# Two-layer transformer trunk with adaptive modulation, feed-forward, convolution and latent attention

A Trainium2 kernel in Tile, and a series of changes to it. Each change is traced through the code, then its result is given.

The kernel builds a list of jobs and issues them in order under `tc.manual_schedule()`, with semaphores generated from the tracked reads and writes of tiles. `Weights` streams raw weights by DMA into three `raw` slots and splits each piece but those for `ada` into a high and a low F32R tile, with five slots each; `mm3` and `mm3x` multiply such pairs with three matmuls. Matmul outputs go to six `mm` and two `sm` PSUM banks and are evacuated by ScalarE and VectorE, with some elementwise work on GpSimd. Attention runs as a pipeline over eight heads: `A` transposes q and k, `B` computes scores and exponentials, `C` transposes the probabilities and `Dv` multiplies by the values, each in a later `att` step for the same head. The residual `h` stays in SBUF, and modulation vectors in `mods`, but for the first two of layer 0, are computed by interleaved `ada` jobs whose finishing work is deferred through `pend`.

## The inputs

The reference program's inputs, by name, type and shape:

~~~text
x: float32 [1, 256, 1024]
c: float32 [1, 1024]
ctx: float32 [1, 256, 1024]
c_ctx: float32 [1024]
w_ada: float32 [2, 1024, 9216]
b_ada: float32 [2, 9216]
g_ffn1: float32 [2, 1024]
w_ffn1_in: float32 [2, 1024, 5632]
w_ffn1_out: float32 [2, 2816, 1024]
g_mix: float32 [2, 1024]
w_mix_in: float32 [2, 1024, 1952]
g_q_lat: float32 [2, 384]
w_q_up: float32 [2, 384, 768]
g_kv_lat: float32 [2, 256]
w_kv_up: float32 [2, 256, 1024]
g_q_head: float32 [2, 96]
g_k_head: float32 [2, 96]
g_sgu: float32 [2, 4, 64]
w_spatial: float32 [2, 4, 128, 128]
b_spatial: float32 [2, 4, 128]
w_conv: float32 [2, 3, 256]
g_out: float32 [2, 1024]
w_mix_out: float32 [2, 1024, 1024]
g_ffn2: float32 [2, 1024]
w_ffn2_in: float32 [2, 1024, 5632]
w_ffn2_out: float32 [2, 2816, 1024]
~~~

## The kernel

This version passes the check below. Parts that the changes do not touch are left out, as marked.

~~~python
from contextlib import ExitStack
import concourse.bass as bass
import concourse.tile as tile
from concourse import mybir
from concourse._compat import with_exitstack
from concourse.masks import make_identity
F32 = mybir.dt.float32
F32R = mybir.dt.float32r
AF = mybir.ActivationFunctionType
ALU = mybir.AluOpType
AX = mybir.AxisListType
PSUM = bass.MemoryType.PSUM
L = 2
D = 1024
DK = 8
NLAT = 256
NTOK = 512
DFF = 2816
NPAIR = 22
EPS = 1e-6
H = 8
NOPE = 64
ROPE = 32
QK = 96
VD = 64
QL = 384
KVL = 256
QSCALE = QK ** -0.5
LAT = slice(0, 256)
CTX = slice(256, 512)
RAWB = 3
RAWN = 2048
SUBB = 5
SUBN = 1024
VECS = [("b_ada", 72), ("g_ffn1", 8), ("g_mix", 8), ("g_ffn2", 8), ("g_q_lat", 3), ("g_kv_lat", 2),
        ("g_out", 8), ("w_conv", 6), ("gqn", 1), ("gkn", 1), ("b_sp", 4)]
VOFF = {}
# ... lines 38 to 41 left out
NVEC = _o
ROWS = [("gq_pe", 32), ("gq_pp", 32), ("gk_pe", 32), ("gk_pp", 32), ("g_sgu", 256)]
ROFF = {}
# ... lines 45 to 48 left out
NROW = _o
class Weights:
# ... lines 51 to 71 left out
    def pump(self, preps=None):
        nc = self.nc
        go = True
        left = preps if preps is not None else (0 if self.hold else 1 << 30)
        while go:
            go = False
            while self.dma_i < len(self.raws) and self.dma_i < self.raw_pref + RAWB:
                raw = self.raws[self.dma_i]
                t = self.pool.tile([128, RAWN], F32, tag="raw", name="raw", bufs=RAWB)
                nc.sync.dma_start(out=t[:, 0:raw["n"]], in_=raw["ap"])
                self.raw_t[self.dma_i] = t
                self.dma_i += 1
                go = True
            while left > 0 and self.prep_i < len(self.subs) and self.prep_i < self.sub_pref + SUBB:
                r, (off, n, gains) = self.subs[self.prep_i]
                if r >= self.dma_i:
                    break
                left -= 1
                eng = nc.gpsimd if self.low == "g" or (self.low == "a" and self.prep_i % 2) else nc.vector
                t = self.raw_t[r]
                hi = self.pool.tile([128, SUBN], F32R, tag="whi", name="whi", bufs=SUBB)
                lo = self.pool.tile([128, SUBN], F32R, tag="wlo", name="wlo", bufs=SUBB)
                step = n // len(gains)
                for i, g in enumerate(gains):
                    a, b = i * step, (i + 1) * step
                    src = t[:, off + a:off + b]
                    if g is None:
                        nc.scalar.activation(hi[:, a:b], src, AF.Copy)
                        eng.tensor_tensor(lo[:, a:b], src, hi[:, a:b].bitcast(F32), ALU.subtract)
                    else:
                        nc.scalar.activation(hi[:, a:b], src, AF.Copy, scale=g())
                        nc.vector.scalar_tensor_tensor(
                            lo[:, a:b], src, g(), hi[:, a:b].bitcast(F32), ALU.mult, ALU.subtract)
                self.sub_t[self.prep_i] = (hi, lo)
                self.prep_i += 1
                self.raw_left[r] -= 1
                if self.raw_left[r] == 0:
                    self._raw_done(r)
                go = True
    def _raw_done(self, r):
        self.raw_fin[r] = True
        while self.raw_pref < len(self.raws) and self.raw_fin[self.raw_pref]:
            self.raw_pref += 1
    def take(self):
        self.pump()
        i = self.use_i
        self.use_i += 1
        if i not in self.sub_t:
            self.pump(i + 1 - self.prep_i)
        assert i in self.sub_t, f"weight {i} of {len(self.subs)} is not prepared"
        hi, lo = self.sub_t.pop(i)
        return i, hi, lo
    def done(self, i):
        self.sub_fin[i] = True
        while self.sub_pref < len(self.subs) and self.sub_fin[self.sub_pref]:
            self.sub_pref += 1
        self.pump()
# ... lines 129 to 134 left out
    def done_raw(self, r):
        self._raw_done(r)
        self.pump()
@with_exitstack
def hybrid_trunk_kernel(ctx: ExitStack, tc: tile.TileContext, io: dict, out: bass.AP):
    nc = tc.nc
    PE, ACT, DVE, SP = nc.tensor, nc.scalar, nc.vector, nc.sync
    cp = ctx.enter_context(tc.tile_pool(name="const", bufs=1))
    wp = ctx.enter_context(tc.tile_pool(name="w", bufs=1))
    hp = ctx.enter_context(tc.tile_pool(name="h", bufs=1))
    xp = ctx.enter_context(tc.tile_pool(name="x", bufs=1))
    tp = ctx.enter_context(tc.tile_pool(name="t", bufs=1))
    ps = ctx.enter_context(tc.tile_pool(name="ps", bufs=1, space=PSUM))
    ident = cp.tile([128, 128], F32, name="ident")
    ones = cp.tile([128, 128], F32, name="ones")
    epsc = cp.tile([128, 1], F32, name="epsc")
    scr = cp.tile([128, 1], F32, name="scr")
    cs = cp.tile([128, DK, 32], F32, name="cs")
    craw = cp.tile([128, DK, 2], F32, name="craw")
    vec = cp.tile([128, L, NVEC], F32, name="vec")
    trig = cp.tile([128, 2, 2, 32], F32, name="trig")
    mods = cp.tile([128, L, 9, DK, 2], F32, name="mods")
    amod = cp.tile([128, L, 3, DK, 2], F32, name="amod")
    qtab = cp.tile([128, 2, 2, 32], F32, name="qtab")
    ktab = cp.tile([128, 2, 2, 32], F32, name="ktab")
    gqk = cp.tile([128, 1], F32, name="gqk")
    h = hp.tile([128, DK, NTOK], F32, name="h")
    def vcol(l, name, j=0, n=1):
        o, _ = VOFF[name]
        return vec[:, l, o + j:o + j + n]
    def rowv(l, name):
        o, n = ROFF[name]
        return st["row"][:, o:o + n]
    def mm_bank():
        return ps.tile([128, 512], F32, tag="mm", name="mm", bufs=6)
    def tr_bank():
        return mm_bank()
    def sm_bank():
        return ps.tile([128, 512], F32, tag="sm", name="sm", bufs=2)
    def temp(n, tag, bufs=2, dt=F32):
        return tp.tile([128, n], dt, tag=tag, name=tag, bufs=bufs)
    def preload(func):
        ACT.activation(scr, ones[:, 0:1], func)
# ... lines 178 to 185 left out
    jobs = []
    def job(fn, specs=(), ada=False, lead=2):
        jobs.append((fn, list(specs), ada, lead))
    pend = []
    def ada_finish(l, c, sb):
        trb = sm_bank()
        for j in range(4):
# ... lines 193 to 206 left out
    def ada_tile(l, c, t):
        def fn(W):
            r, raw = W.take_raw()
            if t == 0:
                st["ada"] = sm_bank()
            bank = st["ada"]
            rv = raw[:, :].rearrange("p (k n) -> p k n", k=2)
            for g in range(4):
                kk, half = g // 2, g % 2
                PE.matmul(bank[32 * g:32 * g + 32, :], lhsT=cs[:, 2 * t + kk, :],
                          rhs=rv[:, kk, 512 * half:512 * half + 512],
                          start=(t == 0), stop=(t == 3), skip_group_check=True)
            W.done_raw(r)
            if t == 3:
                sb = temp(512, "sa", 2)
                ACT.activation(sb, bank, AF.Copy)
                pend.append(lambda: ada_finish(l, c, sb))
        return fn
    def ada_spec(l, c, t):
        return {"ap": io["w_ada"][9 * l + c - 2, :, 2048 * t:2048 * t + 2048], "n": 2048, "subs": []}
    ada_queue = []
    def ada_job(lead=2):
        if ada_queue:
            l, c, t = ada_queue.pop(0)
            job(ada_tile(l, c, t), [ada_spec(l, c, t)], ada=True, lead=lead)
    def stats(acc, sl, n):
        fin = stats_a(acc, sl, n)
        return fin()
    def stats_a(acc, sl, n):
        bank = sm_bank()
        nt = (sl.stop - sl.start) // 128
# ... lines 238 to 251 left out
    def bcast(dg):
        bank = sm_bank()
        PE.matmul(bank[:, 0:256], lhsT=ones, rhs=dg, start=True, stop=True)
        return bank
    def split_norm(src, dst_h, dst_l, rb, a, b=None, eng=None):
        eng = eng or DVE
        u = temp(256, "u", 3)
        DVE.scalar_tensor_tensor(u, src, a, rb, ALU.mult, ALU.mult)
        if b is None:
            ACT.activation(dst_h, u, AF.Copy)
            return lambda: eng.tensor_tensor(dst_l, u, dst_h.bitcast(F32), ALU.subtract)
        ACT.activation(dst_h, u, AF.Identity, bias=b)
        return lambda: eng.scalar_tensor_tensor(dst_l, u, b, dst_h.bitcast(F32), ALU.add, ALU.subtract)
    st["xh"] = xp.tile([128, DK, NTOK], F32R, name="xh")
    st["xl"] = xp.tile([128, DK, NTOK], F32R, name="xl")
    def mod_chunk(l, i, k, half, rb):
        s = 0 if half is LAT else 1
        return split_norm(h[:, k, half], st["xh"][:, k, half], st["xl"][:, k, half], rb,
                          amod[:, l, i, k, s:s + 1], mods[:, l, 3 * i, k, s:s + 1])
    def staggered(makers):
        last = None
        for m in makers:
            nxt = m()
            if last:
                last()
            last = nxt
            yield
        last()
        yield
    def mm3(bank, wh, wl, xh, xl, first, last):
        PE.matmul(bank, lhsT=wh, rhs=xh, start=first, stop=False)
        PE.matmul(bank, lhsT=wh, rhs=xl, start=False, stop=False)
        PE.matmul(bank, lhsT=wl, rhs=xh, start=False, stop=last)
    def mm3x(bank, xh, xl, wh, wl, first, last):
        PE.matmul(bank, lhsT=xh, rhs=wh, start=first, stop=False)
        PE.matmul(bank, lhsT=xh, rhs=wl, start=False, stop=False)
        PE.matmul(bank, lhsT=xl, rhs=wh, start=False, stop=last)
    def resid(l, gc, j, bank, half, first, last_use=False):
        s = 0 if half is LAT else 1
        w = slice(0, 256)
        src = bank[:, half] if bank.shape[1] == 512 and not isinstance(bank, tuple) else bank
        DVE.scalar_tensor_tensor(h[:, j, half], src, mods[:, l, gc, j, s:s + 1], h[:, j, half], ALU.mult, ALU.add)
        if last_use:
            return
        acc = st["acc"]
        if first:
            ACT.activation(acc[:, half], h[:, j, half], AF.Square)
        else:
            sq = temp(256, "sq", 2)
            ACT.activation(sq, h[:, j, half], AF.Square)
            DVE.tensor_tensor(acc[:, half], acc[:, half], sq, ALU.add)
    def new_acc():
        st["acc"] = tp.tile([128, NTOK], F32, tag="acc", name="acc", bufs=1)
# ... lines 305 to 316 left out
    def finish(gen):
        for _ in gen:
            pass
    def ffn(l, which, ntok, tail, first=None):
# ... lines 321 to 323 left out
        def in_spec(m):
            return wspec(wi[l, m], 2048, [1024, 1024])
        def half_mm(bank, sub, sl):
            _, wh, wl = sub
            for k in range(DK):
                mm3(bank[:, sl], wh[:, 128 * k:128 * k + 128], wl[:, 128 * k:128 * k + 128],
                    st["xh"][:, k, sl], st["xl"][:, k, sl], k == 0, k == DK - 1)
        def evac(m, ba, bb):
            n = ntok
            sa = temp(512, "sa", 2)
            ACT.activation(sa[:, 0:n], ba[:, 0:n], AF.Silu)
            DVE.tensor_tensor(sa[:, 0:n], sa[:, 0:n], bb[:, 0:n], ALU.mult)
            ACT.activation(st["gh"][:, m, 0:n], sa[:, 0:n], AF.Copy)
            DVE.tensor_tensor(st["gl"][:, m, 0:n], sa[:, 0:n], st["gh"][:, m, 0:n].bitcast(F32), ALU.subtract)
        def start(W):
            st["gpool"] = ExitStack()
            gp = st["gpool"].enter_context(tc.tile_pool(name=f"g{l}{which}", bufs=1))
            st["gh"] = gp.tile([128, NPAIR, ntok], F32R, name="gh")
            st["gl"] = gp.tile([128, NPAIR, ntok], F32R, name="gl")
        job(start)
        def first_two(W):
            c, cc = st.pop("lat_chain"), st.pop("ctx_chain")
            a0, b0, a1 = W.take(), W.take(), W.take()
            banks = [mm_bank() for _ in range(4)]
            def kmm(ks, sl):
                for k in ks:
                    for bank, (_, wh, wl) in zip(banks, (a0, b0, a1)):
# ... lines 351 to 398 left out
        def pair(m):
            def fn(W):
                ba, bb = mm_bank(), mm_bank()
                sl = slice(0, ntok)
                a = W.take()
                half_mm(ba, a, sl)
                W.done(a[0])
                b = W.take()
                half_mm(bb, b, sl)
                W.done(b[0])
                evac(m, ba, bb)
# ... lines 410 to 423 left out
        def out_spec(j):
            return [wspec(wo[l, j][:, 0:2048], 2048, [1024, 1024]), wspec(wo[l, j][:, 2048:2816], 768, [768])]
        def out_mm(bank, sub, k0, nk, sl, dst=None):
            _, wh, wl = sub
            dst = sl if dst is None else dst
# ... lines 429 to 432 left out
        def out_block(j):
            def fn(W):
                if j == 0:
                    new_acc()
                    preload(AF.Sqrt)
                bank = mm_bank()
                sl = slice(0, ntok)
                for k0, nk in ((0, 8), (8, 8), (16, 6)):
                    s = W.take()
                    out_mm(bank, s, k0, nk, sl)
                    W.done(s[0])
                resid(l, gc, j, bank, LAT, j == 0, not both)
                if both:
                    resid(l, gc, j, bank, CTX, j == 0)
                else:
                    SP.dma_start(out=out[:, j, :], in_=h[:, j, LAT])
# ... lines 449 to 459 left out
            def work(i):
                out_mm(bc, subs[i], *parts[i], CTX)
                W.done(subs[i][0])
# ... lines 463 to 469 left out
        def end(W):
            st.pop("gpool").close()
# ... lines 472 to 489 left out
    def mixing(l):
        full = l == 0
        nq = 4 if full else 2
        NQ = nq * 128
        P = {}
        def open_pools(W):
            P["es"] = ExitStack()
            P["per"] = P["es"].enter_context(tc.tile_pool(name=f"per{l}", bufs=1))
            P["es1"] = ExitStack()
            P["p1"] = P["es1"].enter_context(tc.tile_pool(name=f"pa{l}", bufs=1))
            per, p1 = P["per"], P["p1"]
            P["q_tok"] = per.tile([128, nq, H, QK], F32, name="q_tok")
            P["k_tok"] = per.tile([128, 4, H, QK], F32, name="k_tok")
            P["vh"] = per.tile([128, 4, 512], F32R, name="vh")
            P["vl"] = per.tile([128, 4, 512], F32R, name="vl")
            P["rqs"] = per.tile([128, nq, H], F32, name="rqs")
            st["row"] = per.tile([128, NROW], F32, name="row")
            SP.dma_start(out=st["row"], in_=io["row"][:, l])
            P["kvh"] = p1.tile([128, 2, NTOK], F32R, name="kvh")
            P["kvl"] = p1.tile([128, 2, NTOK], F32R, name="kvl")
            P["qlh"] = p1.tile([128, 3, NQ], F32R, name="qlh")
            P["qll"] = p1.tile([128, 3, NQ], F32R, name="qll")
            P["ltn"] = P["k_tok"][:, :, :, :].rearrange("p t h d -> p (t h d)")
            P["nltn"] = 0
            P["kpe"] = p1.tile([128, 4, ROPE], F32, name="kpe")
            P["guv"] = P["q_tok"][:, :, :, :].rearrange("p t h d -> p (t h d)")[:, 0:512 * nq] \
                .rearrange("p (t n) -> p t n", t=nq)
            P["vnh"] = p1.tile([128, nq, 256], F32R, name="vnh")
            P["vnl"] = p1.tile([128, nq, 256], F32R, name="vnl")
            P["stok"] = P["guv"][:, :, 0:256]
            P["cvo"] = p1.tile([128, 2, NQ], F32, name="cvo")
        job(open_pools)
        def mt(n, tag, bufs=2):
            return P["p1"].tile([128, n], F32, tag=tag, name=tag, bufs=bufs)
# ... lines 524 to 546 left out
        def lat_evac(banks, n, name, kpe_tiles=None):
# ... lines 548 to 560 left out
            P[name] = outs
        def lat_tr(name, tiles, nk, dh, dl):
            for o, t in zip(P.pop(name), tiles):
                bk = tr_bank()
# ... lines 565 to 616 left out
        def uv_evac(banks, tiles):
            for bk, t in zip(banks, tiles):
                ACT.activation(P["guv"][:, t], bk, AF.Gelu_apprx_tanh)
# ... lines 620 to 652 left out
        def conv_block(i):
            blk, kind = divmod(i, 3)
            def fn(W):
                s, wh, wl = W.take()
                bk = mm_bank()
                sl = slice(0, NQ)
                for k in range(DK):
                    mm3(bk[:, sl], wh[:, 128 * k:128 * k + 128], wl[:, 128 * k:128 * k + 128],
                        st["xh"][:, k, sl], st["xl"][:, k, sl], k == 0, k == DK - 1)
                W.done(s)
                ns = NQ // 256
                if kind == 0:
                    P["c_sb"] = temp(512, "sa", 2)
                    ACT.activation(P["c_sb"][:, sl], bk[:, sl], AF.Copy)
                elif kind == 1:
                    z = P["z"] = P["p1"].tile([128, 2, 258], F32, tag="z", name="z", bufs=1)
                    DVE.memset(z[:, :, 0:1], 0.0)
                    DVE.memset(z[:, :, 257:258], 0.0)
                    v3 = lambda a: a[:, sl].rearrange("p (s t) -> p s t", s=ns)
                    DVE.tensor_tensor(z[:, 0:ns, 1:257], v3(P["c_sb"]), v3(bk), ALU.mult)
                    y = P["y"] = mt(512, "vtmp", 2)
                    w3 = [vcol(l, "w_conv", 3 * blk + j) for j in range(3)]
                    DVE.tensor_scalar(v3(y), z[:, 0:ns, 0:256], w3[0], None, ALU.mult)
                    DVE.scalar_tensor_tensor(v3(y), z[:, 0:ns, 1:257], w3[1], v3(y), ALU.mult, ALU.add)
                    DVE.scalar_tensor_tensor(v3(y), z[:, 0:ns, 2:258], w3[2], v3(y), ALU.mult, ALU.add)
                else:
                    DVE.tensor_tensor(P["cvo"][:, blk], P["y"][:, sl], bk[:, sl], ALU.mult)
                    if blk == 0:
                        P["cacc"] = mt(512, "cacc", 1)
                        ACT.activation(P["cacc"][:, sl], P["cvo"][:, 0], AF.Square)
                    else:
                        sq = temp(512, "sa", 2)
                        ACT.activation(sq[:, sl], P["cvo"][:, 1], AF.Square)
                        DVE.tensor_tensor(P["cacc"][:, sl], P["cacc"][:, sl], sq[:, sl], ALU.add)
# ... lines 687 to 725 left out
        def halves():
            return (LAT, CTX) if full else (LAT,)
        def y_cv_stats(W):
            P["cdg"] = [stats(P["cacc"], s, 256) for s in halves()]
        def y_cv(W):
            yh, yl = st["xh"], st["xl"]
            for s, dg in zip(halves(), P["cdg"]):
# ... lines 733 to 740 left out
        def k_prep(W):
# ... lines 742 to 748 left out
            P["pss"] = per_t = P["per"].tile([128, 4], F32, name="pss")
# ... lines 750 to 752 left out
            kr = P["kr"] = P["p1"].tile([128, 4, ROPE], F32, name="kr")
# ... lines 754 to 764 left out
        def k_up(W):
            s, wh, wl = W.take()
            for t in range(4):
# ... lines 768 to 786 left out
                DVE.tensor_tensor(kt[:, :, NOPE:QK], P["kr"][:, t].unsqueeze(1).broadcast_to([128, H, ROPE]),
                                  rb.broadcast_to([128, H, ROPE]), ALU.mult)
        def v_up(W):
            s, wh, wl = W.take()
            for t in range(4):
# ... lines 792 to 800 left out
        def q_up(W):
            subs = [W.take() for _ in range(3)]
            for t in range(nq):
                bks = [mm_bank(), mm_bank()]
                ts_ = slice(128 * t, 128 * t + 128)
                for k in range(3):
                    i, wh, wl = subs[k]
                    for e in range(2):
                        wc = slice(384 * e, 384 * e + 384)
                        mm3x(bks[e][:, 0:384], P["qlh"][:, k, ts_], P["qll"][:, k, ts_], wh[:, wc], wl[:, wc],
                             k == 0, k == 2)
                    if t == nq - 1:
                        W.done(i)
                m = temp(8, "hm", 2)
                r = temp(8, "hr", 2)
                qt = P["q_tok"][:, t]
                for e in range(2):
                    sq = temp(512, "sa", 2)
                    ACT.activation(sq[:, 0:384], bks[e][:, 0:384], AF.Square)
                    ACT.activation(qt[:, 4 * e:4 * e + 4], bks[e][:, 0:384].rearrange("p (h d) -> p h d", h=4), AF.Copy)
                    DVE.tensor_reduce(m[:, 4 * e:4 * e + 4], sq[:, 0:384].rearrange("p (h d) -> p h d", h=4),
                                      AX.X, ALU.add)
                DVE.tensor_scalar(m, m, 1.0 / QK, EPS, ALU.mult, ALU.add)
                ACT.activation(m, m, AF.Sqrt)
                DVE.reciprocal(r, m)
                DVE.tensor_scalar(P["rqs"][:, t], r, QSCALE, None, ALU.mult)
                pe = qt[:, :, NOPE:QK]
                if t < 2:
                    t2 = mt(256, "qt2", 2)
# ... lines 830 to 835 left out
                    DVE.tensor_tensor(pe, pe, qtab[:, 0, t].unsqueeze(1).broadcast_to([128, H, ROPE]), ALU.mult)
                    DVE.tensor_tensor(pe, pe, t2[:, :].rearrange("p (h e) -> p h e", h=H), ALU.add)
                else:
                    DVE.tensor_tensor(pe, pe, rowv(l, "gq_pe").unsqueeze(1).broadcast_to([128, H, ROPE]), ALU.mult)
        job(y_sg)
        job(k_prep)
        job(k_up, ku_spec)
        job(y_cv_stats)
        job(q_up, qu_spec)
        job(v_up, vu_spec)
        job(y_cv)
        def close_p1(W):
            P.pop("es1").close()
            P["es2"] = ExitStack()
            P["p2"] = P["es2"].enter_context(tc.tile_pool(name=f"pb{l}", bufs=1))
            P["at"] = P["p2"].tile([128, 4, NQ], F32, name="at")
            new_acc()
            P["aacc"] = st["acc"][:, 0:NQ]
            preload(AF.Exp)
        job(close_p1)
        def A(n):
            p2 = P["p2"]
            res = []
            for nm, src, nt, g in (("q", P["q_tok"], nq, None), ("k", P["k_tok"], 4, gqk)):
                bk = tr_bank()
                for t in range(nt):
                    PE.transpose(bk[0:QK, 128 * t:128 * t + 128], src[:, t, n, :], ident)
                w = 128 * nt
                th = p2.tile([128, 512], F32R, tag=nm + "Th", name=nm + "Th", bufs=2)
                tl = p2.tile([128, 512], F32R, tag=nm + "Tl", name=nm + "Tl", bufs=2)
                if g is None:
                    ACT.activation(th[0:QK, 0:w], bk[0:QK, 0:w], AF.Copy)
                    DVE.tensor_tensor(tl[0:QK, 0:w], bk[0:QK, 0:w], th[0:QK, 0:w].bitcast(F32), ALU.subtract)
                else:
                    ACT.activation(th[0:QK, 0:w], bk[0:QK, 0:w], AF.Copy, scale=g[0:QK])
                    DVE.scalar_tensor_tensor(tl[0:QK, 0:w], bk[0:QK, 0:w], g[0:QK], th[0:QK, 0:w].bitcast(F32),
                                             ALU.mult, ALU.subtract)
                res += [th, tl]
            P["T", n] = res
        def B(n):
            p2 = P["p2"]
            qh, ql, kh, kl = P.pop(("T", n))
            mx = temp(4, "mx", 2)
            nb = temp(4, "nb", 2)
            sm = temp(4, "sm", 2)
            rs = temp(4, "rs", 2)
            probs = []
            views = {}
            streams = (0, 2) if full else (0,)
            for s in streams:
                ks = slice(0, 512) if s == 0 else CTX
                nk = ks.stop - ks.start
                if s == 0:
                    views[s] = [mm_bank(), mm_bank()]
                else:
                    bk = mm_bank()
                    views[s] = [bk[:, 0:256], bk[:, 256:512]]
                for i in range(2):
                    qs = slice(128 * (s + i), 128 * (s + i) + 128)
                    mm3x(views[s][i], qh[0:QK, qs], ql[0:QK, qs], kh[0:QK, ks], kl[0:QK, ks], True, True)
                if s == 0:
                    for i in range(2):
                        DVE.tensor_reduce(mx[:, s + i:s + i + 1], views[s][i], AX.X, ALU.max)
                else:
                    DVE.tensor_reduce(mx[:, 2:4], bk[:, :].rearrange("p (t n) -> p t n", t=2), AX.X, ALU.max)
                DVE.scalar_tensor_tensor(nb[:, s:s + 2], mx[:, s:s + 2], -1.0, P["rqs"][:, s:s + 2, n],
                                         ALU.mult, ALU.mult)
                for i in range(2):
                    p = p2.tile([128, nk], F32, tag=f"p{s}{i}", name=f"p{s}", bufs=2)
                    ACT.activation(p, views[s][i], AF.Exp, bias=nb[:, s + i:s + i + 1],
                                   scale=P["rqs"][:, s + i, n:n + 1], accum_out=sm[:, s + i:s + i + 1])
                    probs.append(p)
            def norm():
                for s in streams:
                    DVE.reciprocal(rs[:, s:s + 2], sm[:, s:s + 2])
                    for i in range(2):
                        p = probs[s + i]
                        nc.gpsimd.tensor_scalar(p, p, rs[:, s + i:s + i + 1], None, ALU.mult)
            P["p", n] = probs
            return norm
        def C(n):
            p2 = P["p2"]
            probs = P.pop(("p", n))
            pt = {}
            groups = [(0, 0), (0, 2)] + ([(2, 0)] if full else [])
            for s, k0 in groups:
                bk = tr_bank()
                for kt in range(2):
                    for i in range(2):
                        p = probs[s + i]
                        o = 256 * kt + 128 * i
                        PE.transpose(bk[:, o:o + 128], p[:, 128 * (k0 + kt):128 * (k0 + kt) + 128], ident)
                ph = p2.tile([128, 512], F32R, tag=f"ph{s}{k0}", name="ph", bufs=1)
                pl = p2.tile([128, 512], F32R, tag=f"pl{s}{k0}", name="pl", bufs=1)
                ACT.activation(ph, bk, AF.Copy)
                DVE.tensor_tensor(pl, bk, ph.bitcast(F32), ALU.subtract)
                for kt in range(2):
                    c = slice(256 * kt, 256 * kt + 256)
                    pt.setdefault(s, []).append((ph[:, c], pl[:, c]))
            P["pt", n] = pt
        def Dv(n):
            pt = P.pop(("pt", n))
            bk = sm_bank()
            hc = slice(64 * n, 64 * n + 64)
            for s in ((0, 2) if full else (0,)):
                o = bk[0:64, 128 * s:128 * s + 256]
                nk = len(pt[s])
                for i, (ph, pl) in enumerate(pt[s]):
                    kt = i if s == 0 else 2 + i
                    mm3(o, P["vh"][:, kt, hc], P["vl"][:, kt, hc], ph, pl, i == 0, i == nk - 1)
            r0 = 64 * (n % 2)
            ACT.activation(P["at"][r0:r0 + 64, n // 2], bk[0:64, 0:NQ], AF.Copy)
            if n % 2:
                j = n // 2
                if j == 0:
                    ACT.activation(P["aacc"], P["at"][:, 0], AF.Square)
                else:
                    sq = temp(512, "sa", 2)
                    ACT.activation(sq[:, 0:NQ], P["at"][:, j], AF.Square)
                    DVE.tensor_tensor(P["aacc"], P["aacc"], sq[:, 0:NQ], ALU.add)
        def att(i):
            def fn(W):
                norm = None
                if 0 <= i - 2 < H:
                    norm = B(i - 2)
                if i < H:
                    A(i)
                if norm:
                    norm()
                if i == H + 1:
                    preload(AF.Sqrt)
                if 0 <= i - 4 < H:
                    Dv(i - 4)
                if 0 <= i - 3 < H:
                    C(i - 3)
                if i > H:
                    P["mo"].append(W.take())
                    mo_begin()
            return fn
        def mo_spec(j):
            return [wspec(io["w_mo"][l, j], 1024, [1024])]
        def mo_mm(bank, sub, ks, sl, first, last):
            _, wh, wl = sub
            for k in ks:
                mm3(bank[:, sl], wh[:, 128 * k:128 * k + 128], wl[:, 128 * k:128 * k + 128],
                    st["xh"][:, k, sl], st["xl"][:, k, sl], first and k == ks[0], last and k == ks[-1])
        SC, AT = (4, 5, 6, 7), (0, 1, 2, 3)
        sl = slice(0, NQ)
        def mo_begin():
            j = len(P["mo"]) - 1
            P["mob"].append(mm_bank())
            mo_mm(P["mob"][j], P["mo"][j], SC, sl, True, False)
        P["mob"], P["mo"] = [], []
        for i in range(H + 4):
            job(att(i), mo_spec(i - H - 1) if i > H else [])
        def mo_head(W):
            yh, yl = st["xh"], st["xl"]
            subs, banks = P["mo"], P["mob"]
            dgs = [stats(P["aacc"], s, 512) for s in halves()]
            rbs = [bcast(dg) for dg in dgs]
            finish(staggered([lambda c=c, s=s, rb=rb: split_norm(
                P["at"][:, c, s], yh[:, c, s], yl[:, c, s], rb[:, 0:256], vcol(l, "g_out", c), eng=nc.gpsimd if c % 2 else None)
                for c in range(4) for s, rb in zip(halves(), rbs)]))
            new_acc()
            for j in range(3):
                mo_mm(banks[j], subs[j], AT, sl, False, True)
                W.done(subs[j][0])
                for s in halves():
                    resid(l, 5, j, banks[j], s, j == 0)
        job(mo_head)
        def mo_block(j):
            def fn(W):
                s = W.take()
                bank = mm_bank()
                mo_mm(bank, s, SC + AT, sl, True, True)
                W.done(s[0])
                for hf in halves():
                    resid(l, 5, j, bank, hf, False)
            return fn
        for j in range(3, 6):
            job(mo_block(j), mo_spec(j))
        def mo_last(W):
            subs = [W.take(), W.take()]
            W.hold = True
            W.low = "g"
            for s, j in zip(subs, (6, 7)):
                bl = mm_bank()
                mo_mm(bl, s, SC + AT, LAT, True, True)
                resid(l, 5, j, bl, LAT, False)
            if full:
                bc = [mm_bank(), mm_bank()]
                def work(i):
                    if i == 0:
                        mo_mm(bc[0], subs[0], SC + AT, CTX, True, True)
                        W.done(subs[0][0])
                        resid(l, 5, 6, bc[0], CTX, False)
                    elif i == 1:
                        mo_mm(bc[1], subs[1], SC, CTX, True, False)
                    else:
                        mo_mm(bc[1], subs[1], AT, CTX, False, True)
                        W.done(subs[1][0])
                boundary(l, 2)(W, work, lambda: resid(l, 5, 7, bc[1], CTX, False))
            else:
                W.done(subs[0][0])
                W.done(subs[1][0])
                c = chain(l, 2, LAT)
                step(c, 3)
                st["lat_chain"] = c
            P.pop("es2").close()
            P.pop("es").close()
        job(mo_last, mo_spec(6) + mo_spec(7))
    def ada0_spec(j):
        return {"ap": io["w_ada0"][j], "n": 2048, "subs": []}
    def init(W):
# ... lines 1050 to 1052 left out
        SP.dma_start(out=vec, in_=io["vec"])
        W.hold = True
        W.pump()
        make_identity(nc, ident)
# ... lines 1057 to 1062 left out
        new_acc()
        bank = sm_bank()
        for k in range(DK):
            sq = temp(512, "sa", 2)
            if k % 2:
                ACT.activation(sq, h[:, k], AF.Square)
            else:
                DVE.tensor_tensor(sq, h[:, k], h[:, k], ALU.mult)
            for t in range(4):
                PE.matmul(bank[:, t:t + 1], lhsT=sq[:, 128 * t:128 * t + 128], rhs=ones[:, 0:1],
                          start=(k == 0 and t == 0), stop=(k == DK - 1), skip_group_check=True)
        def init_stats():
            m = temp(4, "mx", 2)
            r = temp(4, "nb", 2)
            DVE.tensor_scalar(m, bank[:, 0:4], 1.0 / D, EPS, ALU.mult, ALU.add)
            ACT.activation(m, m, AF.Sqrt)
            DVE.reciprocal(r, m)
            dgs = []
            for s in range(2):
                dg = temp(256, "diag", 2)
                for i in range(2):
                    DVE.tensor_scalar(dg[:, 128 * i:128 * i + 128], ident, r[:, 2 * s + i:2 * s + i + 1], None, ALU.mult)
                dgs.append(dg)
            return dgs
        st["init_stats"] = init_stats
    job(init)
    def first_blocks(in_spec, evac, half_mm):
        third = in_spec(2)
# ... lines 1091 to 1094 left out
        def ada0(W, j):
            r, raw = W.take_raw()
            bank = sm_bank()
            rv = raw[:, :].rearrange("p (k n) -> p k n", k=8)
            for rnd in range(2):
                for g in range(4):
                    PE.matmul(bank[32 * g:32 * g + 32, 0:256], lhsT=cs[:, 4 * rnd + g, :], rhs=rv[:, 4 * rnd + g, :],
                              start=(rnd == 0), stop=(rnd == 1), skip_group_check=True)
            W.done_raw(r)
            sb = temp(256, "u", 3)
            ACT.activation(sb, bank[:, 0:256], AF.Copy)
            return sb
        def ada0_fin(j, sb):
            trb = sm_bank()
            for e in range(2):
                PE.transpose(trb[:, 128 * e:128 * e + 128], sb[:, 128 * e:128 * e + 128], ident)
            v = trb[:, 0:256].rearrange("p (e g m) -> p e m g", e=2, g=4)
            m = mods[:, 0, 0:2, j]
            o, _ = VOFF["b_ada"]
            bias = vec[:, 0, o:o + 16].rearrange("p (c j) -> p c j", c=2)[:, :, j:j + 1].broadcast_to([128, 2, 2])
            DVE.tensor_reduce(m, v[:, :, 0:2, :], AX.X, ALU.add)
            DVE.tensor_tensor(m, m, bias, ALU.add)
            g = vcol(0, "g_ffn1", j).broadcast_to([128, 2])
            DVE.scalar_tensor_tensor(amod[:, 0, 0, j], mods[:, 0, 1, j], 1.0, g, ALU.add, ALU.mult)
        def fn(W):
            sbs = {0: ada0(W, 0)}
            fins = st.pop("init_stats")()
            rbs = st["acc"]
            for s, dg in zip((LAT, CTX), fins):
                ACT.activation(rbs[:, s], bcast(dg)[:, 0:256], AF.Copy)
            preload(AF.Silu)
            banks = [mm_bank() for _ in range(5)]
            subs = []
            def mm_k(i, k):
                _, wh, wl = subs[i]
                mm3(banks[i], wh[:, 128 * k:128 * k + 128], wl[:, 128 * k:128 * k + 128],
                    st["xh"][:, k], st["xl"][:, k], k == 0, k == DK - 1)
            def chunk(k):
                ada0_fin(k, sbs.pop(k))
                finish(staggered([lambda s=s: mod_chunk(0, 0, k, s, rbs[:, s]) for s in (LAT, CTX)]))
            W.low = "g"
            chunk(0)
            W.pump(1)
            W.low = "v"
            W.pump(1)
            sbs[1] = ada0(W, 1)
            subs += [W.take(), W.take()]
            for k in range(DK - 2):
                chunk(k + 1)
                if k + 2 < DK:
                    sbs[k + 2] = ada0(W, k + 2)
                if k < 2:
                    W.pump(2 - k)
                for i in range(len(subs)):
                    for kk in (range(0, k + 1) if i >= 2 * k else (k,)):
                        mm_k(i, kk)
                if k == 0:
                    subs += [W.take(), W.take()]
                elif k == 1:
                    subs += [W.take()]
            chunk(DK - 1)
            W.hold = False
            W.low = "v"
            for i in range(5):
                for k in (DK - 2, DK - 1):
                    mm_k(i, k)
                W.done(subs[i][0])
                if i in (1, 3):
                    evac(i // 2, banks[i - 1], banks[i])
            b2 = W.take()
            bk = mm_bank()
            half_mm(bk, b2, slice(0, NTOK))
            W.done(b2[0])
            evac(2, banks[4], bk)
        job(fn, specs)
        return 3
    ada_queue += [(0, c, t) for c in (2, 4, 3, 5, 7, 6) for t in range(4)]
# ... lines 1172 to 1181 left out
    ffn(1, 2, NLAT, None)
    raws, late = [], []
    for n, (fn, specs, ada, lead) in enumerate(jobs):
        if ada and lead:
            late.append([lead, specs[0]])
            continue
        raws += specs
        if specs and not ada:
            for e in late:
                e[0] -= 1
            while late and late[0][0] <= 0:
                raws.append(late.pop(0)[1])
    raws += [e[1] for e in late]
    with tc.manual_schedule():
        W = Weights(nc, wp, raws)
        for fn, _, _, _ in jobs:
            old, pend[:] = pend[:], []
            fn(W)
            for f in old:
                f()
        assert W.use_i == len(W.subs) and W.ada_i == len(W.adas)
def _layout(i):
    import numpy as np
    f = {k: np.asarray(v) for k, v in i.items()}
    o = {}
    def cols(v):
        v = v.reshape(L, -1, 128)
        return np.transpose(v, (2, 0, 1))
    def blocks(w, n):
        a, kk, nn = w.shape
        return np.transpose(w.reshape(a, kk // 128, 128, nn // n, n), (0, 3, 2, 1, 4))
    def flat(w):
        a, kk, nn = w.shape
        return np.transpose(w.reshape(a, kk // 128, 128, nn), (0, 2, 1, 3)).reshape(a, 128, -1)
    tok = np.concatenate([f["x"][0], f["ctx"][0]], axis=0)
    o["h"] = np.transpose(tok.reshape(NTOK, DK, 128), (2, 1, 0))
    o["cc"] = np.transpose(np.stack([f["c"][0], f["c_ctx"]]).reshape(2, DK, 128), (2, 1, 0))
    ada = blocks(f["w_ada"], 1024).reshape(L * 9, 128, -1)
    o["w_ada"] = ada[2:]
    first = blocks(f["w_ada"][:, :, 0:2048], 128)[0].reshape(2, DK, 128, DK, 128)
    o["w_ada0"] = np.transpose(first, (1, 2, 3, 0, 4)).reshape(DK, 128, -1)
    for n in (1, 2):
        w = f[f"w_ffn{n}_in"]
        ab = [blocks(w[:, :, e * DFF:(e + 1) * DFF], 128).reshape(L, NPAIR, 128, -1) for e in range(2)]
        o[f"w_ffn{n}_in"] = np.concatenate(ab, axis=3)
        o[f"w_ffn{n}_out"] = blocks(f[f"w_ffn{n}_out"], 128).reshape(L, DK, 128, -1)
    wm = f["w_mix_in"]
    sg0 = QL + KVL + ROPE
# ... lines 1230 to 1232 left out
    o["w_uv"] = flat(wm[:, :, sg0:cv0])
    cv = blocks(wm[:, :, cv0:], 128)
    o["w_cv"] = np.transpose(cv[:, [2, 4, 0, 3, 5, 1]], (0, 2, 1, 3, 4)).reshape(L, 128, -1)
    o["w_qu"] = flat(f["w_q_up"])
    kv = f["w_kv_up"].reshape(L, KVL, H, NOPE + VD)
    o["w_ku"] = flat(kv[..., 0:NOPE].reshape(L, KVL, -1))
    o["w_vu"] = flat(kv[..., NOPE:].reshape(L, KVL, -1))
    o["w_mo"] = blocks(f["w_mix_out"], 128).reshape(L, DK, 128, -1)
    o["w_sp"] = np.transpose(f["w_spatial"], (0, 3, 1, 2)).reshape(L, 128, -1)
    one = np.ones((L, ROPE), np.float32)
    vecs = {
        "b_ada": cols(f["b_ada"]), "g_ffn1": cols(f["g_ffn1"]), "g_mix": cols(f["g_mix"]), "g_ffn2": cols(f["g_ffn2"]),
        "g_q_lat": cols(f["g_q_lat"]), "g_kv_lat": cols(f["g_kv_lat"]), "g_out": cols(f["g_out"]),
        "w_conv": np.transpose(f["w_conv"].reshape(L, 3, 2, 128), (3, 0, 2, 1)).reshape(128, L, 6),
        "b_sp": np.transpose(f["b_spatial"], (2, 0, 1)),
    }
    for n, g in (("gqn", "g_q_head"), ("gkn", "g_k_head")):
        vecs[n] = cols(np.concatenate([f[g][:, 0:NOPE], one, one], axis=1))
    o["vec"] = np.concatenate([vecs[n] for n, _ in VECS], axis=2)
    def swap(g):
        return g.reshape(L, 2, 2, 8)[:, :, ::-1, :].reshape(L, ROPE)
    gq, gk = f["g_q_head"][:, NOPE:], f["g_k_head"][:, NOPE:]
    rows = np.concatenate([gq, swap(gq), gk, swap(gk), f["g_sgu"].reshape(L, -1)], axis=1)
    o["row"] = np.broadcast_to(rows[None], (128, L, NROW))
    pos = np.arange(NLAT)
# ... lines 1258 to 1261 left out
    sign = np.tile(np.repeat(np.array([-1.0, 1.0], np.float32), 8), 2)
# ... lines 1263 to 1265 left out
def kernel(**inputs):
# ... lines 1267 to 1273 left out
    for name, a in _layout(inputs).items():
        arrays[f"in_{name}"] = a
        aps[name] = nc.dram_tensor(f"in_{name}", a.shape, _mybir.dt.from_np(a.dtype), kind="ExternalInput").ap()
    out = nc.dram_tensor("out_0", (128, DK, NLAT), F32, kind="ExternalOutput").ap()
# ... lines 1278 to 1283 left out
~~~

## The check

Each version is built for the chip and then run in the instruction-level simulator with its race detector on. The run must end, and the outputs must be finite and agree with the reference within bounds. A version can fail by a data race (a PSUM bank conflict among them), a semaphore race, a deadlock, NaN or inf, wrong values, a read of memory that it has not written, or a refusal by the build. The simulator fills memory that was never written with NaN and refuses most reads of bytes that still belong to an earlier tile. Tile gives a tile its slot at its first write; tiles of one tag take their slots in the order in which the code first writes them, while other ready work may be reordered; a deadlock over slots is found when the kernel is built.

## Change 1, to the kernel above

~~~diff
--- before.py
+++ after.py
@@ -1084,7 +1084,7 @@
                     DVE.tensor_scalar(dg[:, 128 * i:128 * i + 128], ident, r[:, 2 * s + i:2 * s + i + 1], None, ALU.mult)
                 dgs.append(dg)
             return dgs
-        st["init_stats"] = init_stats
+        st["init_dg"] = init_stats()
     job(init)
     def first_blocks(in_spec, evac, half_mm):
         third = in_spec(2)
@@ -1101,7 +1101,7 @@
                     PE.matmul(bank[32 * g:32 * g + 32, 0:256], lhsT=cs[:, 4 * rnd + g, :], rhs=rv[:, 4 * rnd + g, :],
                               start=(rnd == 0), stop=(rnd == 1), skip_group_check=True)
             W.done_raw(r)
-            sb = temp(256, "u", 3)
+            sb = temp(512, "sa", 2)[:, 0:256]
             ACT.activation(sb, bank[:, 0:256], AF.Copy)
             return sb
         def ada0_fin(j, sb):
@@ -1117,9 +1117,9 @@
             g = vcol(0, "g_ffn1", j).broadcast_to([128, 2])
             DVE.scalar_tensor_tensor(amod[:, 0, 0, j], mods[:, 0, 1, j], 1.0, g, ALU.add, ALU.mult)
         def fn(W):
+            fins = st.pop("init_dg")
+            rbs = st["acc"]
             sbs = {0: ada0(W, 0)}
-            fins = st.pop("init_stats")()
-            rbs = st["acc"]
             for s, dg in zip((LAT, CTX), fins):
                 ACT.activation(rbs[:, s], bcast(dg)[:, 0:256], AF.Copy)
             preload(AF.Silu)
~~~

The change runs `init_stats` at the end of `init`, storing its result as `st["init_dg"]`, and moves the `sb` tile of `ada0` from tag `u` to a slice of tag `sa`. Two things are to be checked: whether each `sb` is read by `ada0_fin` before its `sa` slot is reused, and whether both `diag` tiles keep their contents until `bcast` reads them.

Tag `sa` has two slots. `ada0(W, 0)` writes one `sb`, and `chunk(0)` pops it in `ada0_fin(k, sbs.pop(k))` before `sbs[1] = ada0(W, 1)`. In the loop, for k from 0 to 5, `chunk(k + 1)` pops its tile before `sbs[k + 2]` is made, and `chunk(DK - 1)` pops the eighth.

One `sb` at most is therefore waiting for its two transposes, which read columns 0 to 255, the ones that the copy wrote. The other `sa` tiles up to the end of `fn` are the `sq` of `init`, read by matmuls issued there, and those of `evac`, after the last `chunk`. `split_norm` draws on `u`. Every `sb` is read before its slot returns.

`init_stats` writes two `diag` tiles, and the tag has two slots. Its read of `bank[:, 0:4]` is issued inside `init`, so that `sm` bank can be released. Before the two `bcast(dg)` calls, `fn` issues only `ada0(W, 0)`, which takes one `sm` bank and one `sa` tile and no `diag` tile. `st.pop("init_dg")` returns the same list, so both diagonals reach their matmuls intact.

Verdict: it passes the check.

Result: the version passed the check.

## Change 2, to the kernel above

~~~diff
--- before.py
+++ after.py
@@ -1133,9 +1133,9 @@
                 ada0_fin(k, sbs.pop(k))
                 finish(staggered([lambda s=s: mod_chunk(0, 0, k, s, rbs[:, s]) for s in (LAT, CTX)]))
             W.low = "g"
-            chunk(0)
             W.pump(1)
             W.low = "v"
+            chunk(0)
             W.pump(1)
             sbs[1] = ada0(W, 1)
             subs += [W.take(), W.take()]
@@ -1194,7 +1194,10 @@
     raws += [e[1] for e in late]
     with tc.manual_schedule():
         W = Weights(nc, wp, raws)
-        for fn, _, _, _ in jobs:
+        for fn, _, ada, _ in jobs:
+            if ada:
+                fn(W)
+                continue
             old, pend[:] = pend[:], []
             fn(W)
             for f in old:
@@ -1216,8 +1219,8 @@
     tok = np.concatenate([f["x"][0], f["ctx"][0]], axis=0)
     o["h"] = np.transpose(tok.reshape(NTOK, DK, 128), (2, 1, 0))
     o["cc"] = np.transpose(np.stack([f["c"][0], f["c_ctx"]]).reshape(2, DK, 128), (2, 1, 0))
-    ada = blocks(f["w_ada"], 1024).reshape(L * 9, 128, -1)
-    o["w_ada"] = ada[2:]
+    ada = blocks(f["w_ada"], 512).reshape(L * 9, 2, 128, -1)
+    o["w_ada"] = np.transpose(ada[2:], (0, 2, 1, 3)).reshape(16, 128, -1)
     first = blocks(f["w_ada"][:, :, 0:2048], 128)[0].reshape(2, DK, 128, DK, 128)
     o["w_ada0"] = np.transpose(first, (1, 2, 3, 0, 4)).reshape(DK, 128, -1)
     for n in (1, 2):
~~~

The change moves one `W.pump(1)` ahead of `chunk(0)`, lets `ada` jobs pass without flushing `pend`, and lays out `w_ada` in blocks of 512 columns. Two things are to be checked: whether each deferred `ada_finish` writes `mods` before its first reader, and whether each slice of `rv` in `ada_tile` holds the k block and column half that its `cs` operand and output rows assume.

At t = 3 `ada_tile` appends an `ada_finish` to `pend`, and the loop now runs such entries only after the next job that is not `ada`. Apart from the pumping in `W.done_raw`, an `ada` job issues four matmuls and at t = 3 one copy, and reads no `mods`. The new branch, like the moved `W.pump(1)`, changes times of issue and not the numbers in `bank`.

Those numbers come from the layout. `blocks(f["w_ada"], 512)` and the transpose order each row's 8192 columns as column half, then k block, then 512 columns. Tile t starts at column 2048 * t, so it holds half t // 2 and k blocks 4 * (t % 2) to 4 * (t % 2) + 3. `ada_tile` is unchanged: it reads `rv[:, kk, 512 * half:512 * half + 512]` as k block 2 * t + kk of column half `half`.

At t = 0, g = 1 it wants block 0 of half 1 and gets block 1 of half 0, multiplied by `cs[:, 0, :]`. For g = 0, tiles 2 and 3 add half 1 into the rows of half 0. `mods` is built from wrong sums.

Verdict: it gives wrong values.

Result: the version gave wrong values.

~~~text
output 0 (1, 256, 1024): relative error 1.398e+00 (under 2e-2 is asked for); farthest at (0, 4, 850): 104.22721862792969 for -70.85224151611328
~~~

## Change 3, to the kernel above

~~~diff
--- before.py
+++ after.py
@@ -905,14 +905,11 @@
                     ACT.activation(p, views[s][i], AF.Exp, bias=nb[:, s + i:s + i + 1],
                                    scale=P["rqs"][:, s + i, n:n + 1], accum_out=sm[:, s + i:s + i + 1])
                     probs.append(p)
-            def norm():
-                for s in streams:
-                    DVE.reciprocal(rs[:, s:s + 2], sm[:, s:s + 2])
-                    for i in range(2):
-                        p = probs[s + i]
-                        nc.gpsimd.tensor_scalar(p, p, rs[:, s + i:s + i + 1], None, ALU.mult)
+                DVE.reciprocal(rs[:, s:s + 2], sm[:, s:s + 2])
+                for i in range(2):
+                    eng = DVE if s + i == 0 else nc.gpsimd
+                    eng.tensor_scalar(probs[s + i], probs[s + i], rs[:, s + i:s + i + 1], None, ALU.mult)
             P["p", n] = probs
-            return norm
         def C(n):
             p2 = P["p2"]
             probs = P.pop(("p", n))
~~~

The change removes `norm` from `B` and normalises each stream's probabilities directly after its exponentials, using `DVE` for the first tile and `nc.gpsimd` for the others. Two things are to be checked: whether `probs[s + i]` and the `sm` columns are complete for the stream when its reciprocal and scaling are issued, and whether `att` works with what `B` now returns.

Each pass of `for s in streams` appends two tiles to `probs`: indices 0 and 1 for s = 0, then 2 and 3 for s = 2. The two `AF.Exp` activations of that pass write those tiles and, by `accum_out`, columns s and s + 1 of `sm`. The new `DVE.reciprocal(rs[:, s:s + 2], sm[:, s:s + 2])` stands after them in the same pass, so both columns and both list entries exist, and the tracked writes make the reciprocal wait for ScalarE.

Each `tensor_scalar` reads and rewrites one whole tile in place, so no element is read after another has replaced it. The engine choice touches only who scales: tile 0 on VectorE, the rest on GpSimd, all in SBUF. The scaling is ordered behind `rs` by its read of that tile.

`B` now returns `None`. `att` does `norm = B(i - 2)` and later `if norm:`, which skips the call, so nothing is scaled twice. `C(n)` transposes `probs` one `att` step later, behind every scaling of that head.

Verdict: it passes the check.

Result: the version passed the check.

## Change 4, to the kernel above

~~~diff
--- before.py
+++ after.py
@@ -964,11 +964,13 @@
                     norm()
                 if i == H + 1:
                     preload(AF.Sqrt)
+                    P["mo"] = [W.take()]
+                    mo_begin()
                 if 0 <= i - 4 < H:
                     Dv(i - 4)
                 if 0 <= i - 3 < H:
                     C(i - 3)
-                if i > H:
+                if i == H + 2:
                     P["mo"].append(W.take())
                     mo_begin()
             return fn
@@ -985,24 +987,28 @@
             j = len(P["mo"]) - 1
             P["mob"].append(mm_bank())
             mo_mm(P["mob"][j], P["mo"][j], SC, sl, True, False)
-        P["mob"], P["mo"] = [], []
+        P["mob"] = []
         for i in range(H + 4):
-            job(att(i), mo_spec(i - H - 1) if i > H else [])
+            job(att(i), mo_spec(i - H - 1) if i in (H + 1, H + 2) else [])
         def mo_head(W):
             yh, yl = st["xh"], st["xl"]
             subs, banks = P["mo"], P["mob"]
+            subs.append(W.take())
+            mo_begin()
             dgs = [stats(P["aacc"], s, 512) for s in halves()]
+            subs.append(W.take())
+            mo_begin()
             rbs = [bcast(dg) for dg in dgs]
             finish(staggered([lambda c=c, s=s, rb=rb: split_norm(
                 P["at"][:, c, s], yh[:, c, s], yl[:, c, s], rb[:, 0:256], vcol(l, "g_out", c), eng=nc.gpsimd if c % 2 else None)
                 for c in range(4) for s, rb in zip(halves(), rbs)]))
             new_acc()
-            for j in range(3):
+            for j in range(4):
                 mo_mm(banks[j], subs[j], AT, sl, False, True)
                 W.done(subs[j][0])
                 for s in halves():
                     resid(l, 5, j, banks[j], s, j == 0)
-        job(mo_head)
+        job(mo_head, mo_spec(2) + mo_spec(3))
         def mo_block(j):
             def fn(W):
                 s = W.take()
@@ -1012,7 +1018,7 @@
                 for hf in halves():
                     resid(l, 5, j, bank, hf, False)
             return fn
-        for j in range(3, 6):
+        for j in range(4, 6):
             job(mo_block(j), mo_spec(j))
         def mo_last(W):
             subs = [W.take(), W.take()]
@@ -1070,7 +1076,7 @@
                 DVE.tensor_tensor(sq, h[:, k], h[:, k], ALU.mult)
             for t in range(4):
                 PE.matmul(bank[:, t:t + 1], lhsT=sq[:, 128 * t:128 * t + 128], rhs=ones[:, 0:1],
-                          start=(k == 0 and t == 0), stop=(k == DK - 1), skip_group_check=True)
+                          start=(k == 0), stop=(k == DK - 1), skip_group_check=True)
         def init_stats():
             m = temp(4, "mx", 2)
             r = temp(4, "nb", 2)
~~~

The change redistributes the early `mo` blocks over `att` and `mo_head`, raises their number to four, and sets `start` for all four columns at `k == 0` in `init`. Two things are to be checked: whether the `mm` and weight slots suffice for four open `mo` blocks, and whether every column of `bank` in `init` keeps its `k == 0` product when later products accumulate.

`att` opens block 0 at i = 9 and block 1 at i = 10, and `mo_head` takes blocks 2 and 3, matching `mo_spec(2) + mo_spec(3)`. Four banks of six `mm` slots are open, while `stats` and `bcast` draw on `sm`. Four weight pairs of `SUBB = 5` are held until `W.done(subs[j][0])`. `subs` and `banks` are the same lists that `mo_begin` works on, so this place holds.

In `init` the four columns of `bank` lie in one 2 KiB bank, and each matmul writes all 128 partitions. The Trainium skill's page "PSUM — Partial Sum Buffer" states that a first matmul clears the written bits of the whole bank in the quadrants that it touches, and that a later one overwrites where the bit is clear.

With `start=(k == 0)`, t = 1, 2 and 3 each clear the bits again. After k = 0 only column 3 has its bit. At k = 1 columns 0, 1 and 2 are overwritten, losing their first product. `init_stats` then divides by the full `D` a sum that lacks 128 of 1024 squares for 384 tokens, so their first normalisation is too large.

Verdict: it gives wrong values.

Result: the version gave wrong values.

~~~text
output 0 (1, 256, 1024): relative error 3.001e-01 (under 2e-2 is asked for); farthest at (0, 21, 360): -38.0883903503418 for 31.566043853759766
~~~

## Change 5, on top of change 3

~~~diff
--- before.py
+++ after.py
@@ -855,36 +855,37 @@
         job(close_p1)
         def A(n):
             p2 = P["p2"]
-            res = []
-            for nm, src, nt, g in (("q", P["q_tok"], nq, None), ("k", P["k_tok"], 4, gqk)):
-                bk = tr_bank()
+            res, highs, lows = [], [], []
+            for nm, src, nt, bank in (("q", P["q_tok"], nq, mm_bank), ("k", P["k_tok"], 4, sm_bank)):
+                bk = bank()
                 for t in range(nt):
                     PE.transpose(bk[0:QK, 128 * t:128 * t + 128], src[:, t, n, :], ident)
                 w = 128 * nt
                 th = p2.tile([128, 512], F32R, tag=nm + "Th", name=nm + "Th", bufs=2)
                 tl = p2.tile([128, 512], F32R, tag=nm + "Tl", name=nm + "Tl", bufs=2)
-                if g is None:
-                    ACT.activation(th[0:QK, 0:w], bk[0:QK, 0:w], AF.Copy)
-                    DVE.tensor_tensor(tl[0:QK, 0:w], bk[0:QK, 0:w], th[0:QK, 0:w].bitcast(F32), ALU.subtract)
+                o, oh, ol = bk[0:QK, 0:w], th[0:QK, 0:w], tl[0:QK, 0:w]
+                if nm == "q":
+                    highs.append(lambda o=o, oh=oh: ACT.activation(oh, o, AF.Copy))
+                    lows.append(lambda o=o, oh=oh, ol=ol: DVE.tensor_tensor(ol, o, oh.bitcast(F32), ALU.subtract))
                 else:
-                    ACT.activation(th[0:QK, 0:w], bk[0:QK, 0:w], AF.Copy, scale=g[0:QK])
-                    DVE.scalar_tensor_tensor(tl[0:QK, 0:w], bk[0:QK, 0:w], g[0:QK], th[0:QK, 0:w].bitcast(F32),
-                                             ALU.mult, ALU.subtract)
+                    g = gqk[0:QK]
+                    highs.append(lambda o=o, oh=oh: ACT.activation(oh, o, AF.Copy, scale=g))
+                    lows.append(lambda o=o, oh=oh, ol=ol: DVE.scalar_tensor_tensor(
+                        ol, o, g, oh.bitcast(F32), ALU.mult, ALU.subtract))
                 res += [th, tl]
             P["T", n] = res
-        def B(n):
+            return highs, lows
+        def B(n, lows):
             p2 = P["p2"]
             qh, ql, kh, kl = P.pop(("T", n))
             mx = temp(4, "mx", 2)
             nb = temp(4, "nb", 2)
             sm = temp(4, "sm", 2)
             rs = temp(4, "rs", 2)
-            probs = []
+            streams = (0, 2) if full else (0,)
             views = {}
-            streams = (0, 2) if full else (0,)
             for s in streams:
                 ks = slice(0, 512) if s == 0 else CTX
-                nk = ks.stop - ks.start
                 if s == 0:
                     views[s] = [mm_bank(), mm_bank()]
                 else:
@@ -893,13 +894,20 @@
                 for i in range(2):
                     qs = slice(128 * (s + i), 128 * (s + i) + 128)
                     mm3x(views[s][i], qh[0:QK, qs], ql[0:QK, qs], kh[0:QK, ks], kl[0:QK, ks], True, True)
-                if s == 0:
-                    for i in range(2):
-                        DVE.tensor_reduce(mx[:, s + i:s + i + 1], views[s][i], AX.X, ALU.max)
-                else:
-                    DVE.tensor_reduce(mx[:, 2:4], bk[:, :].rearrange("p (t n) -> p t n", t=2), AX.X, ALU.max)
+            def bias(s):
                 DVE.scalar_tensor_tensor(nb[:, s:s + 2], mx[:, s:s + 2], -1.0, P["rqs"][:, s:s + 2, n],
                                          ALU.mult, ALU.mult)
+            for i in range(2):
+                DVE.tensor_reduce(mx[:, i:i + 1], views[0][i], AX.X, ALU.max)
+            bias(0)
+            for f in lows:
+                f()
+            if full:
+                DVE.tensor_reduce(mx[:, 2:4], bk[:, :].rearrange("p (t n) -> p t n", t=2), AX.X, ALU.max)
+                bias(2)
+            probs = []
+            for s in streams:
+                nk = 512 if s == 0 else 256
                 for i in range(2):
                     p = p2.tile([128, nk], F32, tag=f"p{s}{i}", name=f"p{s}", bufs=2)
                     ACT.activation(p, views[s][i], AF.Exp, bias=nb[:, s + i:s + i + 1],
@@ -913,7 +921,7 @@
         def C(n):
             p2 = P["p2"]
             probs = P.pop(("p", n))
-            pt = {}
+            pt, highs, lows = {}, [], []
             groups = [(0, 0), (0, 2)] + ([(2, 0)] if full else [])
             for s, k0 in groups:
                 bk = tr_bank()
@@ -930,6 +938,7 @@
                     c = slice(256 * kt, 256 * kt + 256)
                     pt.setdefault(s, []).append((ph[:, c], pl[:, c]))
             P["pt", n] = pt
+            return highs, lows
         def Dv(n):
             pt = P.pop(("pt", n))
             bk = sm_bank()
@@ -940,31 +949,38 @@
                 for i, (ph, pl) in enumerate(pt[s]):
                     kt = i if s == 0 else 2 + i
                     mm3(o, P["vh"][:, kt, hc], P["vl"][:, kt, hc], ph, pl, i == 0, i == nk - 1)
-            r0 = 64 * (n % 2)
-            ACT.activation(P["at"][r0:r0 + 64, n // 2], bk[0:64, 0:NQ], AF.Copy)
-            if n % 2:
-                j = n // 2
-                if j == 0:
-                    ACT.activation(P["aacc"], P["at"][:, 0], AF.Square)
-                else:
-                    sq = temp(512, "sa", 2)
-                    ACT.activation(sq[:, 0:NQ], P["at"][:, j], AF.Square)
-                    DVE.tensor_tensor(P["aacc"], P["aacc"], sq[:, 0:NQ], ALU.add)
+            def evac():
+                r0 = 64 * (n % 2)
+                ACT.activation(P["at"][r0:r0 + 64, n // 2], bk[0:64, 0:NQ], AF.Copy)
+                if n % 2:
+                    j = n // 2
+                    if j == 0:
+                        ACT.activation(P["aacc"], P["at"][:, 0], AF.Square)
+                    else:
+                        sq = temp(512, "sa", 2)
+                        ACT.activation(sq[:, 0:NQ], P["at"][:, j], AF.Square)
+                        DVE.tensor_tensor(P["aacc"], P["aacc"], sq[:, 0:NQ], ALU.add)
+            return evac
         def att(i):
             def fn(W):
-                norm = None
+                highs, lows = P.pop("late", ([], []))
+                for f in highs:
+                    f()
                 if 0 <= i - 2 < H:
-                    norm = B(i - 2)
-                if i < H:
-                    A(i)
-                if norm:
-                    norm()
-                if i == H + 1:
+                    B(i - 2, lows)
+                else:
+                    for f in lows:
+                        f()
+                if i == H + 2:
                     preload(AF.Sqrt)
                 if 0 <= i - 4 < H:
-                    Dv(i - 4)
+                    Dv(i - 4)()
                 if 0 <= i - 3 < H:
-                    C(i - 3)
+                    highs, lows = C(i - 3)
+                    for f in highs + lows:
+                        f()
+                if i < H:
+                    P["late"] = A(i)
                 if i > H:
                     P["mo"].append(W.take())
                     mo_begin()
~~~

The change defers `A`'s evacuations to the next `att` through `P["late"]`, puts the k transposes in `sm` banks, regroups `B`, and moves `preload(AF.Sqrt)` one step later. Two things are to be checked: whether all four tiles of `P["T", n]` are written before `B` multiplies them, and whether the `sm` bank held between steps leaves a slot for `Dv`.

`A(n)` runs at the end of `att(n)` and leaves its four evacuations in `P["late"]`. `att(n + 1)` pops them, runs both `highs` first, and runs both `lows` inside `B(n - 1, lows)` or, where no `B` is due, in the `else` branch. `B(n)` comes in `att(n + 2)`, so all four tiles are written one step earlier. Each tag has two slots: while head n is read, head n + 1 is being written, and it takes the slot of head n - 1, whose matmuls were issued the step before.

The k bank takes one of two `sm` slots at the end of `att(n)`. In `att(n + 1)` its two readers are issued before `Dv(i - 4)()`, which takes the other slot and copies it out at once; the next `A` follows both. No `ada` job stands between `att(0)` and `mo_head`, where in layer 0 the two banks of `rbs` fill `sm` in the passing kernel, so no `ada` bank is held there through these steps. The q bank adds one to the three `mm` banks of `B`, four of six.

`preload(AF.Sqrt)` now stands at i = 10, after the last `AF.Exp` of `B(7)` at i = 9. `C` returns two empty lists, and its evacuations are still issued inline.

Verdict: it passes the check.

Result: the version passed the check.

## Change 6, on top of change 5

~~~diff
--- before.py
+++ after.py
@@ -932,8 +932,8 @@
                         PE.transpose(bk[:, o:o + 128], p[:, 128 * (k0 + kt):128 * (k0 + kt) + 128], ident)
                 ph = p2.tile([128, 512], F32R, tag=f"ph{s}{k0}", name="ph", bufs=1)
                 pl = p2.tile([128, 512], F32R, tag=f"pl{s}{k0}", name="pl", bufs=1)
-                ACT.activation(ph, bk, AF.Copy)
-                DVE.tensor_tensor(pl, bk, ph.bitcast(F32), ALU.subtract)
+                highs.append(lambda ph=ph, bk=bk: ACT.activation(ph, bk, AF.Copy))
+                lows.append(lambda ph=ph, pl=pl, bk=bk: DVE.tensor_tensor(pl, bk, ph.bitcast(F32), ALU.subtract))
                 for kt in range(2):
                     c = slice(256 * kt, 256 * kt + 256)
                     pt.setdefault(s, []).append((ph[:, c], pl[:, c]))
~~~

The change collects the `ph` and `pl` evacuations of `C` into `highs` and `lows`, which `att` runs after all the transposes of `C`. Two things are to be checked: whether the `mm` slots hold all of the transposed banks until both of their readers have run, and whether every `ph` and `pl` is written before `Dv` reads the views stored in `pt`.

`C` transposes into at most three `mm` banks, one per entry of `groups`, and `att` now reads them only in `for f in highs + lows`. Before that, `B` in the same step has issued every read of its three banks, and its `lows` have issued the last read of the q bank. `A` takes its bank after the loop. The only others held are `mo` banks: at i = 10, the last step with a `C`, one is open. Three and one make four of six slots, so no transpose waits for an evacuation that stands behind it.

The lambdas bind the tiles that they use as default arguments, so each keeps its own group's tiles. The list order issues up to three copies to `ph`, then as many subtractions that read `ph` and `bk` and write `pl`. `pt` stores views of the same tiles.

`Dv(n)` reads those views in the next `att` step, behind all of these writes. In that step `Dv(i - 4)` precedes `C(i - 3)`, so the single slot of each `ph` and `pl` tag is read before the next head's evacuations rewrite it.

Verdict: it passes the check.

Result: the version passed the check.

## Change 7, on top of change 5

~~~diff
--- before.py
+++ after.py
@@ -913,11 +913,14 @@
                     ACT.activation(p, views[s][i], AF.Exp, bias=nb[:, s + i:s + i + 1],
                                    scale=P["rqs"][:, s + i, n:n + 1], accum_out=sm[:, s + i:s + i + 1])
                     probs.append(p)
-                DVE.reciprocal(rs[:, s:s + 2], sm[:, s:s + 2])
-                for i in range(2):
-                    eng = DVE if s + i == 0 else nc.gpsimd
-                    eng.tensor_scalar(probs[s + i], probs[s + i], rs[:, s + i:s + i + 1], None, ALU.mult)
+            def norm():
+                for s in streams:
+                    DVE.reciprocal(rs[:, s:s + 2], sm[:, s:s + 2])
+                    for i in range(2):
+                        p = probs[s + i]
+                        nc.gpsimd.tensor_scalar(p, p, rs[:, s + i:s + i + 1], None, ALU.mult)
             P["p", n] = probs
+            return norm
         def C(n):
             p2 = P["p2"]
             probs = P.pop(("p", n))
@@ -932,8 +935,8 @@
                         PE.transpose(bk[:, o:o + 128], p[:, 128 * (k0 + kt):128 * (k0 + kt) + 128], ident)
                 ph = p2.tile([128, 512], F32R, tag=f"ph{s}{k0}", name="ph", bufs=1)
                 pl = p2.tile([128, 512], F32R, tag=f"pl{s}{k0}", name="pl", bufs=1)
-                ACT.activation(ph, bk, AF.Copy)
-                DVE.tensor_tensor(pl, bk, ph.bitcast(F32), ALU.subtract)
+                highs.append(lambda ph=ph, bk=bk: ACT.activation(ph, bk, AF.Copy))
+                lows.append(lambda ph=ph, pl=pl, bk=bk: DVE.tensor_tensor(pl, bk, ph.bitcast(F32), ALU.subtract))
                 for kt in range(2):
                     c = slice(256 * kt, 256 * kt + 256)
                     pt.setdefault(s, []).append((ph[:, c], pl[:, c]))
~~~

The change puts the normalisation in `B` back into a returned `norm` function on `nc.gpsimd`, and defers the `ph` and `pl` evacuations of `C` to `highs` and `lows`. Two things are to be checked: whether the transposed banks stay in their `mm` slots until the deferred evacuations read them, and whether the scaling by `rs` is issued before `C` transposes `probs`.

`C` fills at most three `mm` banks, and `att` issues their reads in `for f in highs + lows` directly after `C` returns. By then the reads of the three banks of `B` and of the q bank are issued, and at most one `mo` bank is open, so four of six slots are in use. The lambdas bind `ph`, `pl` and `bk` per group. The banks hold until they are read.

`B` now defines `norm`, which holds the only `DVE.reciprocal(rs[:, s:s + 2], sm[:, s:s + 2])` and the only scaling of `probs`, and returns it. In the version it starts from, `att` calls `B(i - 2, lows)` as a bare statement and drops the value; no line of `att` calls `norm`.

`P["p", n]` therefore holds raw exponentials. `C(n)` transposes them in the next step, and `Dv` multiplies them by the values, so each head's output carries the row sum that `sm` holds. That sum differs from head to head, while the later norm over `P["aacc"]` applies one factor per token across all heads. The heads enter the mix with wrong weights.

Verdict: it gives wrong values.

Result: the version gave wrong values.

~~~text
output 0 (1, 256, 1024): relative error 2.091e-01 (under 2e-2 is asked for); farthest at (0, 39, 265): -15.638202667236328 for 41.79356002807617
~~~
